# A change to a kernel

A Trainium2 kernel in Tile. Each change is traced through the code before it is run; then its result is given, and at the end why.

## The inputs

From the reference program:

~~~python
D_MODEL = 1024
BATCH = 1
SEQ = 256
DEPTH = 2
HEAD_DIM = 64
N_HEADS_TOTAL = D_MODEL // HEAD_DIM
N_HEADS_FOX = N_HEADS_TOTAL // 2
N_HEADS_SB = N_HEADS_TOTAL - N_HEADS_FOX
N_HEADS_SWA = N_HEADS_TOTAL
N_KV_SWA = max(1, N_HEADS_SWA // 8)
WINDOW = 128
Q_BLOCK = 128
ROPE_THETA = 500000.0
ROPE_DIM = HEAD_DIM // 4
D_FF = ((8 * D_MODEL // 3 + 127) // 128) * 128
N_EXPERTS = 8
TOP_K = 2
D_FF_EXPERT = 7 * D_MODEL // 2
D_PLE = 256
LN_EPS = 1e-5
N_EVEN = (DEPTH + 1) // 2
N_ODD = DEPTH // 2
DEEPNORM_ALPHA = (2.0 * DEPTH) ** 0.25
DEEPNORM_BETA = (8.0 * DEPTH) ** -0.25
FOX_W = N_HEADS_FOX * HEAD_DIM
SB_W = N_HEADS_SB * HEAD_DIM
AB_IN = 3 * FOX_W + N_HEADS_FOX + 3 * SB_W
AB_SPLITS = [FOX_W, 2 * FOX_W, 3 * FOX_W, 3 * FOX_W + N_HEADS_FOX,
             3 * FOX_W + N_HEADS_FOX + SB_W, 3 * FOX_W + N_HEADS_FOX + 2 * SB_W]
SWA_IN = (N_HEADS_SWA + 2 * N_KV_SWA) * HEAD_DIM
kernel_name = 'fox_stickbreak_swa_sink_moe_deepnorm_ple'
def setup_inputs(seed: int = 0) -> dict:
    key = jax.random.key(seed)
    ks = jax.random.split(key, 20)
    nrm = lambda k, shape, s: jax.random.normal(k, shape, F32) * s
    return {
        'x': nrm(ks[0], (BATCH, SEQ, D_MODEL), 1.0),
        'p': nrm(ks[1], (DEPTH, BATCH, SEQ, D_PLE), 1.0),
        'ln_mix_g': 1.0 + nrm(ks[2], (DEPTH, D_MODEL), 0.02),
        'ln_mix_b': nrm(ks[3], (DEPTH, D_MODEL), 0.02),
        'ln_ffn_g': 1.0 + nrm(ks[4], (DEPTH, D_MODEL), 0.02),
        'ln_ffn_b': nrm(ks[5], (DEPTH, D_MODEL), 0.02),
        'ab_w_in': nrm(ks[6], (N_EVEN, D_MODEL, AB_IN), D_MODEL ** -0.5),
        'ab_b_f': jax.random.uniform(ks[7], (N_EVEN, N_HEADS_FOX), F32, 1.0, 5.0),
        'ab_w_out': nrm(ks[8], (N_EVEN, FOX_W + SB_W, D_MODEL), (FOX_W + SB_W) ** -0.5 * DEEPNORM_BETA),
        'c_w_qkv': nrm(ks[9], (N_ODD, D_MODEL, SWA_IN), D_MODEL ** -0.5),
        'c_sinks': nrm(ks[10], (N_ODD, N_HEADS_SWA), 1.0),
        'c_w_out': nrm(ks[11], (N_ODD, N_HEADS_SWA * HEAD_DIM, D_MODEL), (N_HEADS_SWA * HEAD_DIM) ** -0.5 * DEEPNORM_BETA),
        'ffn_w_gate_up': nrm(ks[12], (N_EVEN, D_MODEL, 2 * D_FF), D_MODEL ** -0.5),
        'ffn_w_down': nrm(ks[13], (N_EVEN, D_FF, D_MODEL), D_FF ** -0.5 * DEEPNORM_BETA),
        'router_w': nrm(ks[14], (N_ODD, D_MODEL, N_EXPERTS), D_MODEL ** -0.5),
        'router_b': nrm(ks[15], (N_ODD, N_EXPERTS), 0.01),
        'moe_w_gate_up': nrm(ks[16], (N_ODD, N_EXPERTS, D_MODEL, 2 * D_FF_EXPERT), D_MODEL ** -0.5),
        'moe_w_down': nrm(ks[17], (N_ODD, N_EXPERTS, D_FF_EXPERT, D_MODEL), D_FF_EXPERT ** -0.5 * DEEPNORM_BETA),
        'ple_w_gate': nrm(ks[18], (DEPTH, D_MODEL, D_MODEL), D_MODEL ** -0.5),
        'ple_w_proj': nrm(ks[19], (DEPTH, D_PLE, D_MODEL), D_PLE ** -0.5 * 0.5),
    }
def setup_inputs(seed=0):
    import zlib
    import numpy as np
    out = dict(_drawn_inputs(seed))
    spreads = {}
    factors = {'c_sinks': 6.513, 'router_b': 7.297}
    for name, (base, spread) in spreads.items():
        noise = np.random.default_rng([zlib.crc32(name.encode()), seed]).standard_normal(out[name].shape)
        drawn = base * np.exp(spread * noise) if base else spread * noise
        out[name] = __import__('jax').numpy.asarray(drawn.astype(out[name].dtype))
    for name, factor in factors.items():
        out[name] = (out[name] * factor).astype(out[name].dtype)
    return out
~~~

## The kernel

This version passes the check below. Parts that the changes do not touch are left out, as marked.

~~~python
import functools
from types import SimpleNamespace
import numpy as np
from contextlib import ExitStack, contextmanager, nullcontext
import concourse.bass as bass
import concourse.tile as tile
from concourse import mybir
from concourse._compat import with_exitstack
F32 = mybir.dt.float32
F32R = mybir.dt.float32r
BF16 = mybir.dt.bfloat16
I32 = mybir.dt.int32
AF = mybir.ActivationFunctionType
ALU = mybir.AluOpType
AX = mybir.AxisListType
P = 128
S = 256
D = 1024
NB = S // P
DFF = 2816
NE = 8
FE = 3584
FQ = 1024
NEG = -1.0e30
# ... lines 25 to 31 stand in the diff
    c = np.zeros((P, C_END), np.float32)
    i = np.arange(P)
    row, col = i[:, None], i[None, :]
    c[:, C_ID:C_ID + P] = row == col
    causal = np.where(col <= row, 0.0, NEG)
    c[:, C_FOX + P:C_FOX + 2 * P] = causal
    c[:, C_SWA:C_SWA + P] = np.where(col > row, 0.0, NEG)
    c[:, C_SWA + P:C_SWA + 2 * P] = causal
    c[:, C_SBM:C_SBM + P] = row < col
    c[:, C_SBB:C_SBB + P] = np.where(row < col, 0.0, NEG)
    c[:, C_NTRI:C_NTRI + P] = np.where(row >= col, -1.0, 0.0)
    c[:, C_TRI:C_TRI + P] = row <= col
    c[:, C_IOTA:C_IOTA + P] = col
    inv = (np.float32(500000.0) ** (-np.arange(8, dtype=np.float32) * np.float32(2.0) / np.float32(16.0))).astype(np.float32)
    for b in range(NB):
        ang = ((b * P + i).astype(np.float32)[:, None] * inv[None, :]).astype(np.float32)
        co, si = np.cos(ang), np.sin(ang)
        c[:, C_ROPE + 32 * b:C_ROPE + 32 * (b + 1)] = np.concatenate([co, co, -si, si], axis=1)
    c[:, C_E8:C_E8 + 8] = (i % 32)[:, None] == np.arange(8)[None, :]
# ... lines 51 to 56 stand in the diff
          ab_b_f, ab_w_out, c_w_qkv, c_sinks, c_w_out, ffn_w_gate_up, ffn_w_down, router_w, router_b,
          moe_w_gate_up, moe_w_down, ple_w_gate, ple_w_proj, out):
    nc = tc.nc
    class Engine:
        kept = False
        def __init__(self, eng):
            self.eng, self.last = eng, None
        def __getattr__(self, name):
            def issue(*args, **kw):
                with after(self.last if Engine.kept else None):
                    self.last = getattr(self.eng, name)(*args, **kw)
                return self.last
            return issue
    @contextmanager
    def in_order():
        for eng in (V, A, T, G):
            eng.last = None
# ... lines 74 to 76 left out
    def after(ins):
        return tc.issue_after(ins.ins) if ins else nullcontext()
    V, A, T, G = (Engine(eng) for eng in (nc.vector, nc.scalar, nc.tensor, nc.gpsimd))
    def pool(name, bufs=1, **kw):
        return tc.tile_pool(name=name, bufs=bufs, **kw)
    cp = ctx.enter_context(pool("cp"))
    big = ctx.enter_context(pool("big"))
# ... lines 84 to 91 left out
    LOOK, LOOKD = 3, 1
    KT = 2
# ... lines 94 to 98 left out
    def acc():
        return psA.tile([P, 512], F32, tag="acc", name="acc")
    def mis():
        return psM.tile([P, 512], F32, tag="mis", name="mis")
    def small(cols, name, bufs=2, dt=F32):
        return sm.tile([P, cols], dt, tag=name, name=name, bufs=bufs)
    def xtile():
        return big.tile([P, D], F32, tag="x", name="x", bufs=2)
    A.preload_act_table_set("natural_log_exp_and_others")
    c = cp.tile([P, C_ATT], F32, name="c")
    A.dma_start(c[:, :P], cst[:, :P])
    xs = [xtile() for _ in range(NB)]
    def load_x(b):
        for n in range(2):
            nc.sync.dma_start(xs[b][:, 512 * n:512 * (n + 1)], x[0, b * P:(b + 1) * P, 512 * n:512 * (n + 1)])
    w_first = [rawp.tile([P, 2048], F32, tag="raw", name="raw", bufs=7) for _ in range(2)]
# ... lines 115 to 117 left out
    nc.sync.dma_start(xs[0][:, :512], x[0, 0:P, :512])
    load_first(0)
    nc.sync.dma_start(xs[0][:, 512:], x[0, 0:P, 512:])
    for k in range(1, 4):
        load_first(k)
    load_first(4, 4)
    ident = c[:, C_ID:C_ID + P]
    rw = cp.tile([P, 8, NE], F32, name="rw")
    identR = cp.tile([P, P], F32R, name="identR")
# ... lines 127 to 135 stand in the diff
        with after(afterL):
            return h, (eng or V).tensor_tensor(dstL, src, dstH, op=ALU.subtract)
    def rawtile(dt=F32):
        return rawp.tile([P, 2048], dt, tag="raw", name="raw", bufs=7)
    def gemm(hl, lhs, nk, w, col0, width, accs, seg=4, kh=2, korder=None, loaded=None, raws=None):
        segs = []
        k0 = 0
        while k0 < nk:
            n = min(4, nk - k0) if nk - k0 > seg else nk - k0
            segs.append((k0, n))
            k0 += n
        for k0, kn in segs:
            parts = {}
            for r0 in range(k0, k0 + kn, 4):
                rn = min(4, k0 + kn - r0)
                if raws:
                    raw = raws[r0 // 4]
# ... lines 153 to 158 left out
                step = 1 if raws and r0 == 0 else kh
# ... lines 160 to 175 left out
    def gemm_full(hl, lhs, nk, w, seg=8, kh=2, korder=None):
        accs = [[None, None] for _ in range(NB)]
        for n in range(2):
            ac = [acc() for _ in range(NB)]
# ... lines 180 to 184 left out
    def tr4(src, n=4):
        ps = mis()
        for i in range(n):
            turned[0] = T.transpose(ps[:, i * P:(i + 1) * P], src[:, i * P:(i + 1) * P], ident)
        return ps
    def xTtile():
        return big.tile([P, 2, 8, P], F32R, tag="xT", name="xT", bufs=2)
    def tsplit(src, dst, n=8):
        for c0 in range(0, n, 4):
            m = min(4, n - c0)
            ps = tr4(src[:, c0 * P:(c0 + m) * P], m)
            pv = ps[:, :m * P].rearrange("p (k t) -> p k t", t=P)
            last = split(dst[:, 0, c0:c0 + m, :], dst[:, 1, c0:c0 + m, :], pv)
        return last
# ... lines 199 to 206 left out
    def ln(z, o, g, bt, st=None):
        if st is None:
            st = small(12, "st")
# ... lines 210 to 215 left out
        rs = small(1, "rs")
        G.tensor_tensor(rs, ve, mhalf, op=ALU.pow)
        for n in range(2):
            sl = slice(512 * n, 512 * (n + 1))
            V.scalar_tensor_tensor(o[:, sl], z[:, sl], mv[:, 0:1], g[:, sl], op0=ALU.subtract, op1=ALU.mult)
            last = V.scalar_tensor_tensor(o[:, sl], o[:, sl], rs, bt[:, sl], op0=ALU.mult, op1=ALU.add)
        return last
    def resid_ln(b, xo, accs, g, bt):
        st = small(12, "st")
# ... lines 225 to 233 left out
    def norm_steps(src, dst, g, bt, xT):
        st, mv, ve, rs = ([small(m, name) for b in range(NB)]
# ... lines 236 to 249 left out
        def turn(b, n):
# ... lines 251 to 264 left out
    def p_prep(layer, hl, pt, pT):
# ... lines 266 to 271 left out
        HL = [[hl.tile([P, HLW], F32R, tag=tag, name=tag) for tag in "HL"] for k in range(2)]
# ... lines 273 to 275 left out
    def p_part(prep, b, n, ac):
        pT, HL = prep
        for k in range(2):
            for j, (a, w) in enumerate(((0, 0), (0, 1), (1, 0))):
                T.matmul(ac, pT[b][:, a, k, :], HL[k][w][:, 512 * n:512 * (n + 1)],
                         start=(k == 0 and j == 0), stop=(k == 1 and j == 2))
        return ac
# ... lines 283 to 293 left out
    def ple_out(b, xt, accs, pp, wp, dst, tag="sg"):
        for n in range(2):
            sl = slice(512 * n, 512 * (n + 1))
# ... lines 297 to 300 left out
    def soft_a(ps, masks, init, sink, wp):
# ... lines 302 to 309 left out
        if sink is not None:
            es = small(2, "es", 4)
# ... lines 312 to 328 left out
    def tm_to_T(accb, b, dst, scale, wp, rope=None):
# ... lines 330 to 336 left out
        ps = tr4(t)
        V.tensor_copy(dst[:, :, b * P:(b + 1) * P], ps.rearrange("p (k t) -> p k t", t=P))
    xT = [xTtile()]
# ... lines 340 to 352 left out
    with pool("hl0", 5, side="right") as hl, ExitStack() as es0:
# ... lines 354 to 363 left out
        at = es1.enter_context(pool("at0", 1, reuse_waits="tile"))
# ... lines 365 to 379 left out
        def qk_group(col, dst, scale, seg=4, loaded=None, raws=None):
# ... lines 381 to 387 left out
        def sb_a(t):
            r2 = []
            for par in range(2):
# ... lines 391 to 393 left out
                T.matmul(ps[:, 256:384], sk[r, t, 128:256], sq[r, t, 128:256], start=False, stop=True,
                         skip_group_check=True)
# ... lines 396 to 405 left out
        def sb_b(t, r2):
# ... lines 407 to 417 left out
            po = r2[0][0]
# ... lines 419 to 436 left out
        def fox_b(t, r2):
            ws = [soft_b(ps, e, at) for ps, e in r2]
            po = r2[0][0]
# ... lines 440 to 465 left out
        A.activation(t1, t1, AF.Exp, scale=-1.0)
        A.activation(t1, t1, AF.Ln, bias=1.0)
        lf = at.tile([P, NB, 8], F32, name="lf")
        V.scalar_tensor_tensor(lf, fa, 0.0, t1, op0=ALU.min, op1=ALU.subtract)
# ... lines 470 to 501 left out
        xT = [xTtile() for b in range(NB)]
        lx = lhs_tok(xT)
        wgu = ffn_w_gate_up[0]
# ... lines 505 to 511 left out
        raws = [rawtile() for k0 in (0, 4)]
# ... lines 513 to 560 left out
        with pool("ff", 1, reuse_waits="tile") as ff:
            hTs = []
            for f0 in range(0, DFF, 512):
# ... lines 564 to 569 left out
                hT = ff.tile([P, 2, 4, S], F32R, tag="hT", name="hT", bufs=6)
# ... lines 571 to 579 left out
            pt = ff.tile([P, NB, 256], F32, tag="hT", name="pt", bufs=6)
            pT = ff.tile([P, NB, 2, 2, P], F32R, tag="hT", name="pT", bufs=6)
            pacc = p_proj(0, hl, [pt[:, b] for b in range(NB)], [pT[:, b] for b in range(NB)])
            xs = [resid_ln(b, xs[b], accs[b], g, bt) for b in range(NB)]
        with pool("pl", 1, reuse_waits="tile") as pl:
            xT = to_xT(xs)
# ... lines 586 to 590 left out
        with pool("at1", 1, reuse_waits="tile") as at:
            xT = to_xT(xs)
# ... lines 593 to 627 left out
            def swa_a(t):
                kv = t // 4
                r2 = []
                for par in range(2):
# ... lines 632 to 636 left out
                    r2.append((ps, soft_a(ps, swam, nsink[:, h:h + 1], sink_bc[:, h:h + 1], at)))
                return r2
            def swa_b(t, r2):
                ws = [soft_b(ps, e, at) for ps, e in r2]
                po = r2[0][0]
                for par in range(2):
                    pv(po, par, [vv[:, 0], vv[:, 1]], 64 * (t // 4), ws[par])
                split(oT[:, 0, t, :], oT[:, 1, t, :], po[:, :S])
# ... lines 645 to 653 left out
            accs = [acc() for _ in range(NB)]
            gemm(hl, lx, 8, w_in, 512, 512, accs)
            for b in range(NB):
                tm_to_T(accs[b], b, qT[:, 4:8, :], 0.125, at, rope)
            swa(range(4, 8))
            g, bt = lnp(ln_mix_g[1:2, :], ln_mix_b[1:2, :])
            accs = gemm_full(hl, lambda b, a, k: oT[:, a, k, b * P:(b + 1) * P], 8, c_w_out[0])
# ... lines 661 to 666 stand in the diff
    turn = [0]
    def ringtile(dt=F32):
        i = TURNS[turn[0] % len(TURNS)]
        turn[0] += 1
        if i != "p":
            return ring.tile([P, 2048], dt, tag="raw" + i, name="raw", bufs=1)
        return rawtile(dt)
    [ring.tile([P, 2048], F32, tag="raw%d" % i, name="raw", bufs=1) for i in range(RB)]
    iota = c[:, C_IOTA:C_IOTA + P]
    lt = c[:, C_LT:C_LT + 64].rearrange("p (j i) -> p j i", i=NE)
    mask = cp.tile([P, NB, NE], F32, name="mask")
    maskB = cp.tile([P, NB, NE], BF16, name="maskB")
    order = cp.tile([P, NB, NE], F32, name="order")
    gate = cp.tile([P, NB, NE], F32, name="gate")
# ... lines 681 to 686 stand in the diff
        return V.tensor_scalar(pm_first[b][:, 0, :], iota, rank[:, b, 0:1], mask[:, b, 0:1], op0=ALU.is_equal, op1=ALU.mult)
    def gather_first(b):
        for k in range(8):
            T.matmul(first[k // 4][:, (k % 4) * P:(k % 4 + 1) * P], xs[b][:, k * P:(k + 1) * P], pm_first[b][:, 0, :],
                     start=(b == 0 and k % 4 == 0), stop=(b == NB - 1), skip_group_check=True)
    made = [None]
    def wsplit(src, n, *after, eng=None):
        H = hl.tile([P, HLW], F32R, tag="H", name="H")[:, :n]
        L = hl.tile([P, HLW], F32R, tag="L", name="L")[:, :n]
        made[0] = split(H, L, src, *after, eng=eng)
        return H, L
    cols = [slice(FQ * q, min(FQ * (q + 1), FE)) for q in range(4)]
    chunks = [(c_.stop - c_.start) // P for c_ in cols]
    def fetch_(dst, src):
# ... lines 701 to 708 stand in the diff
        if tag == "raw":
            t = ringtile()
        elif tag == "lng":
            t = [big.tile([P, D], F32, tag=g, name="raw0", bufs=1) for g in ("lng", "lnb")]
        elif tag == "xlo":
            t = [moe.tile([P, D], F32, tag="xlo", name="raw0", bufs=2) for g in range(2)]
        elif tag == "h":
            t = [moe.tile([P, FQ], F32, tag=g, name="raw0", bufs=1) for g in ("h", "ys")]
        else:
            t = moe.tile([P, 2048], F32, tag="hT", name="raw0", bufs=1)
        if isinstance(t, list):
            for s in range(2):
                load_gu(t[s], 0, i // 8, i % 8, s)
        else:
            load_gu(t.rearrange("p (s n) -> p s n", s=2), 0, i // 8, i % 8)
            t = [t[:, FQ * s:FQ * (s + 1)] for s in range(2)]
        ahead[divmod(i, 8)] = t
    def early(i, afterH, afterL):
        prepared[0, 0, i // 2, i % 2] = wsplit(ahead[0, i // 2][i % 2], FQ, afterH, afterL)
        return made[0]
    prepared = {}
    for b in range(NB):
        t = big.tile([P, 2, 8, P], F32, tag="xT", name="xTf", bufs=2)
        for k0 in range(0, 8, 4):
# ... lines 733 to 735 left out
        ps = mis()
# ... lines 737 to 743 left out
    for b in range(NB):
        ps = lps[b]
# ... lines 746 to 750 left out
        gt = small(128, "gt", 1).rearrange("p (j s i) -> p j s i", s=2, i=NE)
# ... lines 752 to 757 left out
        ps = mis()
# ... lines 759 to 761 left out
        placed.append(place_first(b))
        gather_first(b)
        if b:
            for i in range(1, EARLY):
                ready = early(i, turned_in[1], placed[1])
                if i < EARLYL:
                    readyL = ready[1]
    pt1 = big.tile([P, NB, 256], F32, tag="xT", name="pt1", bufs=2)
    nc.sync.dma_start(pt1, p[1, 0].rearrange("(b p) n -> p b n", p=P))
    accx = xs
    @contextmanager
    def after_gather():
        with tc.issue_after(moved[0].ins), tc.issue_after(moved[1].ins):
            yield
    def keep_x():
        with after_gather():
            for b in range(NB):
                xHL.append((big.tile([P, D], F32R, tag="lng" if b == 0 else "lnb", name="xhi", bufs=1),
                            moe.tile([P, D], F32R, tag="xlo", name="xlo", bufs=2)))
                split(*xHL[b], xs[b], eng=G)
                A.mul(xs[b], xs[b], ALPHA)
    def gates():
        with after_gather():
# ... lines 785 to 792 stand in the diff
                    V.tensor_scalar(oh[:, NE * r:NE * (r + 1)], order[:, b, :], float(r), None, op0=ALU.is_equal)
                pr = small(2 * NE, "pr")
                for r in range(2):
                    V.tensor_tensor(pr[:, NE * r:NE * (r + 1)], oh[:, NE * r:NE * (r + 1)], lgs[b], op=ALU.mult)
                m = small(2, "m")
                V.tensor_reduce(m, pr.rearrange("p (r e) -> p r e", e=NE), axis=AX.X, op=ALU.add)
                gg = small(2, "gg")
                V.tensor_tensor(gg[:, 0:1], m[:, 1:2], m[:, 0:1], op=ALU.subtract)
                A.activation(gg[:, 0:1], gg[:, 0:1], AF.Exp)
                V.tensor_scalar(gg[:, 1:2], gg[:, 0:1], 1.0, None, op0=ALU.add)
                V.reciprocal(gg[:, 1:2], gg[:, 1:2])
                V.tensor_tensor(gg[:, 0:1], gg[:, 0:1], gg[:, 1:2], op=ALU.mult)
# ... lines 805 to 812 stand in the diff
                items += [(e, q, k, s) for k in range(8) for s in range(2 if q < 3 else 1)]
                if e or q:
                    items += [(e - (q == 0), (q - 1) % 4, k) for k in range(chunks[q - 1])]
        items += [(NE - 1, 3, k) for k in range(chunks[3])]
        used, passed = [0], [None]
        def fetch(e, q, k, s=None):
# ... lines 819 to 845 stand in the diff
                    split_[it] = prepared.pop(it, None) or fetch(*it)
        def weights(*it):
            assert items[used[0]] == it
# ... lines 849 to 895 stand in the diff
            for k in range(8):
                for s in range(nn):
                    H, L = weights(e, q, k, s)
                    for n in range(2):
                        sl = slice(512 * n, 512 * (n + 1))
                        for j, (a, W) in enumerate(((0, H), (0, L), (1, H))):
                            mm = T.matmul(ac[2 * s + n], xg[:, a, k, :], W[:, sl],
                                          start=(k == 0 and j == 0), stop=(k == 7 and j == 2))
                if k in hooks:
                    hooks[k](mm)
            emit(LOOK)
            h = moe.tile([P, FQ], F32, tag="h", name="h", bufs=1)
            with tc.issue_after(made[0][0].ins) if LOOK else nullcontext():
                for n in range(nn):
                    sl = slice(512 * n, 512 * (n + 1))
                    A.activation(h[:, sl], ac[n], AF.Silu)
# ... lines 912 to 917 stand in the diff
                hT = moe.tile([P, 2, 8, P], F32R, tag="hT", name="hT", bufs=1)
            with tc.issue_after(passed[0].ins) if passed[0] else nullcontext():
# ... lines 920 to 925 stand in the diff
            hT = st[e]["hT%d" % q]
            held = 2 if e == NE - 1 and q == 3 else 1
            for k0 in range(0, chunks[q], held):
                W_ = [weights(e, q, k) for k in range(k0, k0 + held)]
                for n in range(2):
                    sl = slice(512 * n, 512 * (n + 1))
                    for k in range(k0, k0 + held):
                        H, L = W_[k - k0]
                        for j, (a, W) in enumerate(((0, H), (0, L), (1, H))):
                            mm = T.matmul(y[n], hT[:, a, k, :], W[:, sl], start=(q == 0 and k == 0 and j == 0),
                                          stop=(q == 3 and k == chunks[3] - 1 and j == 2))
                if k == min(KT, chunks[q] - 1):
# ... lines 938 to 945 stand in the diff
                        T.matmul(ps[:, b * P:(b + 1) * P], st[e]["pm"][b],
                                 ident if st[e]["pm"][b].dtype == F32 else identR, start=True, stop=True)
# ... lines 948 to 953 stand in the diff
                        po = mis()
                        with tc.issue_after(after.ins):
                            for a in range(2):
                                T.matmul(po, st[e]["pT"][:, b, :], ys[:, a], start=(a == 0), stop=(a == 1))
                        add(e, b, n, po)
                return go
# ... lines 960 to 979 stand in the diff
                    down(e, q - 1)
                elif e:
                    down(e - 1, 3)
                if q == 3 and e % 2 and e + 1 < NE:
                    gather(e + 1)
# ... lines 985 to 998 stand in the diff
            nc.sync.dma_start(gb[:, D:], ln_ffn_b[1:2, :].broadcast_to([P, D]))
            g, bt = gb[:, :D], gb[:, D:]
            w = ple_w_gate[1].rearrange("(k p) n -> p k n", p=P)
            raws = []
            for n in range(2):
                for k0 in (0, 4):
                    raws.append(ringtile())
                    nc.sync.dma_start(raws[-1].rearrange("p (k n) -> p k n", n=512),
                                      w[:, k0:k0 + 4, 512 * n:512 * (n + 1)])
            pp = ringtile().rearrange("p (b n) -> p b n", b=NB)
# ... lines 1009 to 1022 stand in the diff
                        T.matmul(pos[b, n], pT[:, b, :], ys0[:, a], start=(a == 0), stop=(a == 1))
            def take(b, n):
# ... lines 1025 to 1031 stand in the diff
                G.tensor_tensor(pHL[k][1][:, half[n]], pw[:, D * k:D * (k + 1)][:, half[n]], pHL[k][0][:, half[n]],
                                op=ALU.subtract)
            def w_src(i):
                return raws[i // 2][:, D * (i % 2):D * (i % 2 + 1)]
            def w_high(i):
                if i < 2:
                    H, L = (hl.tile([P, HLW], F32R, tag=tag, name=tag) for tag in "HL")
                else:
                    t = ringtile(F32R)
                    H, L = t[:, :D], t[:, D:]
                w_hl.append((H, L))
                HL[i // 4].extend((H[:, half[j]], L[:, half[j]]) for j in range(2))
                A.copy(H, w_src(i))
            def w_low(i, eng):
                eng.tensor_tensor(w_hl[i][1], w_src(i), w_hl[i][0], op=ALU.subtract)
            w_hl = []
            HH, LH, HL_ = (0, 0), (1, 0), (0, 1)
            def product(ac, b, n, sl, *runs):
                for (a, v), ks in runs:
                    for k in ks:
                        done[b, n, sl.start] = i = done.get((b, n, sl.start), 0) + 1
                        T.matmul(ac[:, sl], xT[b][:, a, k, :], HL[n][k][v][:, sl], start=(i == 1), stop=(i == 24))
            done = {}
            FIRST, LAST, ALL = range(4), range(4, 8), range(8)
            def ple(b, n, ac, sl):
                o = slice(512 * n + sl.start, 512 * n + sl.stop)
                sg = moe.tile([P, 512], F32, tag=("h", "ys")[len(sgs) % 2], name="sg", bufs=1)[:, sl]
                sgs.append(sg)
                A.activation(sg, ac[:, sl], AF.Sigmoid)
                V.tensor_tensor(sg, sg, pp[:, b, o], op=ALU.mult)
                V.tensor_tensor(x2[b][:, o], x2[b][:, o], sg, op=ALU.add)
                nc.sync.dma_start(out[0, b * P:(b + 1) * P, o], x2[b][:, o])
# ... lines 1064 to 1071 stand in the diff
                    for n in range(2):
                        place(b, n)
                pw_low(0, 1)
                for n in range(2):
                    take(0, n)
                do.spread(0)
# ... lines 1078 to 1087 left out
                w_low(0, G)
                w_low(1, G)
                project(0, 1)
                for n in range(2):
                    do.turn(0, n)
# ... lines 1093 to 1115 left out
                w_low(5, G)
                w_high(6)
                w_high(7)
                acs[0, 1] = acc()
                product(acs[0, 1], 0, 1, full, (HH, ALL), (LH, ALL))
                for n in range(2):
                    do.turn(1, n)
# ... lines 1123 to 1125 left out
                w_low(6, G)
# ... lines 1127 to 1129 left out
                acs[1, 0] = acc()
                product(acs[1, 0], 1, 0, full, (HH, ALL), (HL_, ALL))
                product(acs[0, 1], 0, 1, full, (HL_, LAST))
                ple(0, 1, acs[0, 1], full)
                product(acs[1, 0], 1, 0, full, (LH, ALL))
                ple(1, 0, acs[1, 0], full)
                c0 = 0
                for m in NLAST:
                    ac = acc()
# ... lines 1139 to 1149 stand in the diff
def kernel(**inputs):
    import concourse.bacc as bacc
    from concourse.bass_utils import run_bass_kernel_spmd
    nc = bacc.Bacc("TRN2", target_bir_lowering=False, num_devices=1, dynamic_dma_scratch_size=SCRATCH)
    arrays = {"in_cst": shape_constants()}
    for n in _INS:
        arrays["in_" + n] = np.ascontiguousarray(inputs[n])
    args = {n[3:]: nc.dram_tensor(n, a.shape, mybir.dt.from_np(a.dtype), kind="ExternalInput").ap()
            for n, a in arrays.items()}
    args["out"] = nc.dram_tensor("out", (1, S, D), F32, kind="ExternalOutput").ap()
# ... lines 1160 to 1163 left out
~~~

## The check

Each version is built for the chip and then run in the instruction-level simulator with its race detector on. The run must end, and the outputs must be finite and agree with the reference within bounds. A version can fail by a data race, a semaphore race, a deadlock, NaN or inf, wrong values, a read of memory that it has not written, or a refusal by the build. The simulator fills memory that was never written with NaN and refuses most reads of bytes that still belong to an earlier tile. Tile gives a tile its slot at its first write; tiles of one tag take their slots in the order in which the code first writes them, while other ready work may be reordered; a deadlock over slots is found when the kernel is built.

## Change 1, to the kernel above

~~~diff
--- before.py
+++ after.py
@@ -25,7 +25,11 @@
 ALPHA = 4.0 ** 0.25
 EPS = 1e-5
 SCRATCH = 1024
-C_ID, C_IOTA, C_LT, C_RC, C_ATT = 0, 128, 256, 320, 328
+SORTED = (0, 5, 1, 2, 6, 3, 4, 7)
+LIGHT = (0, 1, 0, 0, 1, 0, 0, 1)
+N_HEAVY = 5
+CL = 64
+C_ID, C_IOTA, C_LT, C_RC, C_SR, C_LA, C_ATT = 0, 128, 256, 320, 328, 336, 344
 C_FOX, C_SWA, C_SBM, C_SBB, C_NTRI, C_TRI, C_ROPE, C_E8, C_END = (
     C_ATT + o for o in (0, 256, 512, 640, 768, 896, 1024, 1088, 1096))
 def shape_constants():
@@ -51,6 +55,8 @@
     e = np.arange(NE)
     c[0:8, C_RC:C_RC + 8] = np.eye(8)
     c[:, C_LT:C_LT + 64] = (e[None, :] < e[:, None]).reshape(-1)
+    c[:, C_SR:C_SR + 8] = SORTED
+    c[:, C_LA:C_LA + 8] = np.array(LIGHT) * (P - CL)
     return c
 @with_exitstack
 def trunk(ctx: ExitStack, tc: tile.TileContext, cst, x, p, ln_mix_g, ln_mix_b, ln_ffn_g, ln_ffn_b, ab_w_in,
@@ -127,9 +133,6 @@
     triB = cp.tile([P, P], BF16, name="triB")
     onesB = cp.tile([P, P], BF16, name="onesB")
     V.memset(onesB, 1.0)
-    lgT = cp.tile([64, P], F32, name="lgT")
-    V.memset(lgT, 0.0)
-    V.memset(lgT[32:33, :], 1.0)
     def split(dstH, dstL, src, afterH=None, afterL=None, eng=None):
         with after(afterH):
             h = A.copy(dstH, src)
@@ -661,6 +664,9 @@
             xs = [resid_ln(b, xs[b], accs[b], g, bt) for b in range(NB)]
         es0.close()
         moe = ctx.enter_context(pool("moe", 1, reuse_waits="tile"))
+        lgT = moe.tile([64, P], F32, tag="pTe", name="lgT", bufs=1)
+        V.memset(lgT, 0.0)
+        V.memset(lgT[32:33, :], 1.0)
         pm_first = [moe.tile([P, 2, P], F32, tag="pm%d" % b, name="pm", bufs=2) for b in range(NB)]
     hl = ctx.enter_context(pool("hl1", HLB, side="right", reuse_waits="tile"))
     ring = ctx.enter_context(pool("ring", 1, side="right", reuse_waits="tile")) if RB else None
@@ -681,6 +687,11 @@
     rank = cp.tile([P, NB, NE], F32, name="rank")
     cnt = cp.tile([P, 1], F32, name="cnt")
     cnti = cp.tile([P, 1], I32, name="cnti")
+    idi = cp.tile([P, NE], I32, name="idi")
+    off = cp.tile([P, NE], F32, name="off")
+    maskT = cp.tile([P, NB, NE], F32, name="maskT")
+    rankT = cp.tile([P, NB, NE], F32, name="rankT")
+    gateT = cp.tile([P, NB, NE], F32, name="gateT")
     lgs, xHL, turned_in, lps, placed, moved = [], [], [], [], [], []
     first = [acc() for _ in range(2)]
     def place_first(b):
@@ -701,8 +712,17 @@
         with after(queued[0]):
             queued[0] = nc.sync.dma_start(dst, src)
     queued = [None]
-    def load_gu(dst, e, q, k, s=slice(0, 2)):
-        wgu = moe_w_gate_up[0, e].rearrange("(k p) (s n) -> p k s n", p=P, s=2)
+    ids = {}
+    def of_turn(w, e, static):
+        if static or e == 0:
+            return w[0, e]
+        if not ids:
+            for i in range(1, NE):
+                with after(queued[0]):
+                    ids[i] = nc.values_load(idi[0:1, i:i + 1], engines=[mybir.EngineType.SP], min_val=0, max_val=NE - 1)
+        return w[0, bass.ds(ids[e], 1)].rearrange("o d f -> (o d) f")
+    def load_gu(dst, e, q, k, s=slice(0, 2), static=False):
+        wgu = of_turn(moe_w_gate_up, e, static).rearrange("(k p) (s n) -> p k s n", p=P, s=2)
         fetch_(dst, wgu[:, k, s, cols[q]])
     ahead = {}
     for i, tag in AHEAD:
@@ -785,8 +805,7 @@
             ps = mis()
             for b in range(NB):
                 T.matmul(ps[:, 0:NE], onesB, maskB[:, b, :], start=(b == 0), stop=(b == NB - 1))
-            V.tensor_reduce(cnt, ps[:, 0:NE], axis=AX.X, op=ALU.max)
-            V.tensor_copy(cnti, cnt)
+            arrange(ps[:, 0:NE])
             for b in range(NB):
                 oh = small(2 * NE, "oh")
                 for r in range(2):
@@ -805,8 +824,47 @@
                 V.tensor_scalar(gate[:, b, :], oh[:, 0:NE], gg[:, 1:2], None, op0=ALU.mult)
                 V.scalar_tensor_tensor(gate[:, b, :], oh[:, NE:2 * NE], gg[:, 0:1], gate[:, b, :],
                                        op0=ALU.mult, op1=ALU.add)
-    def experts(slot0, finish):
+            by_turn(gateT, gate)
+    def square(name):
+        return small(128, name, 1)[:, :NE * NE].rearrange("p (i e) -> p i e", e=NE)
+    def across(a):
+        return a[:, None, :].to_broadcast([P, NE, NE])
+    def down_(a):
+        return a[:, :, None].to_broadcast([P, NE, NE])
+    turns = []
+    def by_turn(dst, src):
+        for b in range(NB):
+            t = square("gt")
+            V.tensor_tensor(t, across(src[:, b, :]), turns[0], op=ALU.mult)
+            V.tensor_reduce(dst[:, b, :], t, axis=AX.X, op=ALU.add)
+    def arrange(counts):
+        cn, key, pos, idf, ct = (small(NE, n, 1) for n in ("cn", "key", "pos", "idf", "ct"))
+        V.tensor_copy(cn, counts)
+        V.scalar_tensor_tensor(key, cn, 16.0, iota[:, 0:NE], op0=ALU.mult, op1=ALU.subtract)
+        V.memset(key[:, 0:1], 1.0e6)
+        t = square("gt")
+        V.tensor_tensor(t, across(key), down_(key), op=ALU.is_gt)
+        V.tensor_reduce(pos, t, axis=AX.X, op=ALU.add)
+        turns.append(cp.tile([P, NE, NE], F32, name="turn"))
+        V.tensor_tensor(turns[0], across(pos), down_(c[:, C_SR:C_SR + NE]), op=ALU.is_equal)
+        t = square("gt")
+        V.tensor_tensor(t, across(iota[:, 0:NE]), turns[0], op=ALU.mult)
+        V.tensor_reduce(idf, t, axis=AX.X, op=ALU.add)
+        V.tensor_copy(idi, idf)
+        by_turn(maskT, mask)
+        by_turn(rankT, rank)
+        t = square("gt")
+        V.tensor_tensor(t, across(cn), turns[0], op=ALU.mult)
+        V.tensor_reduce(ct, t, axis=AX.X, op=ALU.add)
+        V.tensor_tensor(ct, ct, c[:, C_LA:C_LA + NE], op=ALU.add)
+        V.tensor_reduce(cnt, ct, axis=AX.X, op=ALU.max)
+        V.tensor_copy(cnti, cnt)
+        V.tensor_scalar(off, pos, N_HEAVY - 0.5, None, op0=ALU.is_lt)
+        V.tensor_scalar(off, off, float(P - CL), float(CL), op0=ALU.mult, op1=ALU.add)
+    def experts(rest, finish):
         st = {}
+        light = (0,) * NE if rest else LIGHT
+        mask_, rank_, gate_ = (mask, rank, gate) if rest else (maskT, rankT, gateT)
         items, raws, split_ = [], {}, {}
         for e in range(NE):
             for q in range(4):
@@ -819,27 +877,29 @@
             if s is None:
                 if k % 2 == 0:
                     raws[0] = raw = ringtile()
-                    wd = moe_w_down[0, e].rearrange("(k p) n -> p k n", p=P)
+                    wd = of_turn(moe_w_down, e, rest).rearrange("(k p) n -> p k n", p=P)
                     step = 1 if e == NE - 1 and q == 3 and k == 2 else 2
                     for i in range(0, 2, step):
                         fetch_(raw[:, D * i:D * (i + step)].rearrange("p (k n) -> p k n", n=D),
                                wd[:, 8 * q + k + i:8 * q + k + i + step, :])
-                return wsplit(raws[0][:, D * (k % 2):D * (k % 2 + 1)], D)
+                return parts(e, raws[0][:, D * (k % 2):D * (k % 2 + 1)], D)
             if q == 3:
                 if k % 2 == 0:
                     raws[2] = t = ringtile()
                     for i in range(2):
-                        load_gu(t[:, D * i:D * (i + 1)].rearrange("p (s n) -> p s n", s=2), e, q, k + i)
-                return wsplit(raws[2][:, D * (k % 2):D * (k % 2 + 1)], D)
+                        load_gu(t[:, D * i:D * (i + 1)].rearrange("p (s n) -> p s n", s=2), e, q, k + i, static=rest)
+                return parts(e, raws[2][:, D * (k % 2):D * (k % 2 + 1)], D)
             if s == 0:
-                raws[2] = ahead.pop((q, k), None) if slot0 == 0 and e == 0 else None
+                raws[2] = ahead.pop((q, k), None) if not rest and e == 0 else None
                 if raws[2] is None:
                     t = ringtile()
-                    load_gu(t.rearrange("p (s n) -> p s n", s=2), e, q, k)
+                    load_gu(t.rearrange("p (s n) -> p s n", s=2), e, q, k, static=rest)
                     raws[2] = [t[:, FQ * s:FQ * (s + 1)] for s in range(2)]
-            hold = slot0 == 0 and e == 0 and q == 0 and k < 6
+            hold = not rest and e == 0 and q == 0 and k < 6
             with after_gather() if hold else nullcontext():
-                return wsplit(raws[2][s], FQ)
+                return parts(e, raws[2][s], FQ)
+        def parts(e, src, n):
+            return src if light[e] else wsplit(src, n)
         def emit(n):
             for it in items[used[0]:used[0] + n]:
                 if it not in split_:
@@ -849,47 +909,120 @@
             emit(1)
             used[0] += 1
             return split_.pop(it)
-        def places(e0, n, dt):
-            pm = []
-            for b in range(NB):
-                t = moe.tile([P, 2, P], dt, tag="pm%d" % b, name="pm", bufs=2)[:, :n, :]
-                for i in range(n):
-                    rk = rank[:, b, e0 + i:e0 + i + 1]
-                    if slot0:
-                        rs = small(1, "rk")
-                        V.tensor_scalar(rs, rk, -float(slot0), None, op0=ALU.add)
-                        rk = rs
-                    G.tensor_scalar(t[:, i, :], iota, rk, mask[:, b, e0 + i:e0 + i + 1], op0=ALU.is_equal, op1=ALU.mult)
-                pm.append(t)
-            return pm
-        def gather1(e):
-            pm = places(e, 1, F32) if e else pm_first
+        def place_of(dst, e, b, n=P):
+            rk = (rank if e == 0 else rank_)[:, b, e:e + 1]
+            if rest:
+                rs = small(1, "rk")
+                V.tensor_tensor(rs, rk, off[:, e:e + 1], op=ALU.subtract)
+                rk = rs
+            G.tensor_scalar(dst, iota[:, :n], rk, mask_[:, b, e:e + 1], op0=ALU.is_equal, op1=ALU.mult)
+        def pmtile(b, dt):
+            return moe.tile([P, 3 * P], dt, tag="pm%d" % b, name="pm", bufs=2)
+        def gather_first_turn():
             xg = xTtile()
             for k0 in range(0, 8, 4):
-                ps = mis() if e else first[k0 // 4]
-                for k in range(4 if e else 0):
+                moved = split(xg[:, 0, k0:k0 + 4, :], xg[:, 1, k0:k0 + 4, :],
+                              first[k0 // 4].rearrange("p (k t) -> p k t", t=P), ready[0], readyL)
+            st[0] = dict(xg=xg, pm=[t[:, 0, :] for t in pm_first])
+            return moved
+        def lighttile():
+            return big.tile([P, 8, CL], F32, tag="xT", name="xL", bufs=2)
+        def gather1(e):
+            pm = []
+            for b in range(NB):
+                t = pmtile(b, F32)
+                for i in range(2):
+                    place_of(t[:, CL * i:CL * (i + 1)], e, b, CL)
+                pm.append(t)
+            xg = lighttile()
+            for k0 in range(0, 8, 4):
+                ps = mis()
+                for k in range(4):
                     for b in range(NB):
-                        T.matmul(ps[:, k * P:(k + 1) * P], xs[b][:, (k0 + k) * P:(k0 + k + 1) * P], pm[b][:, 0, :],
+                        T.matmul(ps[:, k * CL:(k + 1) * CL], xs[b][:, (k0 + k) * P:(k0 + k + 1) * P], pm[b][:, :CL],
                                  start=(b == 0), stop=(b == NB - 1))
-                moved = split(xg[:, 0, k0:k0 + 4, :], xg[:, 1, k0:k0 + 4, :], ps.rearrange("p (k t) -> p k t", t=P),
-                              None if e else ready[0], None if e else readyL)
-            st[e] = dict(xg=xg, pm=[t[:, 0, :] for t in pm])
-            return moved
+                A.copy(xg[:, k0:k0 + 4, :], ps[:, :4 * CL].rearrange("p (k t) -> p k t", t=CL))
+            st[e] = dict(xg=xg, pm=[t[:, :P] for t in pm])
         def gather(e0):
-            pm = places(e0, 2, F32R)
-            xg = [xTtile(), xTtile()]
+            es = sorted((e0, e0 + 1), key=lambda e: light[e])
+            mixed = light[es[1]]
+            pm = []
+            for b in range(NB):
+                t = pmtile(b, F32R)
+                place_of(t[:, :P], es[0], b)
+                if mixed:
+                    for i in range(2):
+                        place_of(t[:, P + CL * i:P + CL * (i + 1)], es[1], b, CL)
+                    place_of(t[:, 2 * P:], es[0], b)
+                else:
+                    place_of(t[:, P:2 * P], es[1], b)
+                pm.append(t)
+            xg = [lighttile() if light[e] else xTtile() for e in es]
+            runs = ((slice(0, P + CL), slice(0, P + CL)), (slice(P + CL, 3 * P), slice(P, 2 * P + CL))) if mixed else \
+                ((slice(0, 2 * P), slice(0, 2 * P)), (slice(0, 2 * P), slice(2 * P, 4 * P)))
             for k in range(8):
                 ps = mis()
-                for a in range(2):
+                for a, (cs, os) in enumerate(runs):
                     for b in range(NB):
-                        T.matmul(ps[:, S * a:S * (a + 1)], xHL[b][a][:, k * P:(k + 1) * P],
-                                 pm[b].rearrange("p e t -> p (e t)"), start=(b == 0), stop=(b == NB - 1))
-                pv_ = ps.rearrange("p (a e t) -> p a e t", a=2, e=2)
-                for i in range(2):
-                    A.copy(xg[i][:, :, k, :], pv_[:, :, i, :])
-            for i in range(2):
-                st[e0 + i] = dict(xg=xg[i], pm=[t[:, i, :] for t in pm])
+                        T.matmul(ps[:, os], xHL[b][a][:, k * P:(k + 1) * P], pm[b][:, cs],
+                                 start=(b == 0 and (a == 0 or not mixed)), stop=(b == NB - 1), skip_group_check=bool(mixed))
+                if mixed:
+                    A.copy(xg[0][:, :, k, :], ps[:, :3 * P].rearrange("p (a t) -> p a t", a=2)[:, :, :P])
+                    A.copy(xg[1][:, k, :], ps[:, P:P + CL])
+                else:
+                    pv_ = ps.rearrange("p (a e t) -> p a e t", a=2, e=2)
+                    for i in range(2):
+                        A.copy(xg[i][:, :, k, :], pv_[:, :, i, :])
+            for i, e in enumerate(es):
+                st[e] = dict(xg=xg[i], pm=[t[:, P * i:P * (i + 1)] for t in pm])
+        def light_gate_up(e, q, hooks):
+            xg = st[e]["xg"]
+            w = 128 * chunks[q] // 2
+            ac = [acc() for _ in range(2)]
+            for k in range(8):
+                if q < 3:
+                    W = [weights(e, q, k, s) for s in range(2)]
+                else:
+                    t = weights(e, q, k, 0)
+                    W = [t[:, :2 * w], t[:, 2 * w:]]
+                for s in range(2):
+                    for n in range(2):
+                        mm = T.matmul(ac[s][CL * n:CL * (n + 1), :w], xg[:, k, :], W[s][:, w * n:w * (n + 1)],
+                                      start=(k == 0), stop=(k == 7))
+                if k in hooks:
+                    hooks[k](mm)
+            emit(LOOK)
+            h = moe.tile([P, FQ], F32, tag="h", name="h", bufs=1)
+            A.activation(h[:, :w], ac[0][:, :w], AF.Silu)
+            V.tensor_tensor(h[:, :w], h[:, :w], ac[1][:, :w], op=ALU.mult)
+            st[e]["h%d" % q] = h
+        def light_trans(e, q):
+            m = chunks[q] // 2
+            last = e == NE - 1 and q == 3
+            if last:
+                hT = ringtile()[:, :8 * CL].rearrange("p (c j t) -> p c j t", c=2, t=CL)
+            else:
+                hT = moe.tile([P, 2, 4, CL], F32, tag="hT", name="hTl", bufs=1)
+            with tc.issue_after(passed[0].ins) if passed[0] else nullcontext():
+                ps = tr4(st[e]["h%d" % q], m)
+            A.copy(hT[:, :, :m, :].rearrange("p c j t -> p j c t"),
+                   ps[:, :m * P].rearrange("p (j c t) -> p j c t", c=2, t=CL))
+            st[e]["hT%d" % q] = hT
+        def light_down(e, q):
+            if q == 0:
+                st[e]["y"] = mis()
+            y, hT = st[e]["y"], st[e]["hT%d" % q]
+            for k in range(chunks[q]):
+                W = weights(e, q, k)
+                for n in range(2):
+                    mm = T.matmul(y[CL * n:CL * (n + 1), :], hT[:, k // (chunks[q] // 2), k % (chunks[q] // 2), :],
+                                  W[:, 512 * n:512 * (n + 1)], start=(q == 0 and k == 0), stop=(q == 3 and k == chunks[3] - 1))
+                if k == min(KT, chunks[q] - 1):
+                    passed[0] = mm
+            emit(LOOKD)
         def gate_up(e, q, hooks={}):
+            if light[e]:
+                return light_gate_up(e, q, hooks)
             xg = st[e]["xg"]
             nn = chunks[q] // 4
             ac = [acc() for _ in range(2 * nn)]
@@ -912,6 +1045,8 @@
                     V.tensor_tensor(h[:, sl], h[:, sl], ac[nn + n], op=ALU.mult)
             st[e]["h%d" % q] = h
         def trans(e, q):
+            if light[e]:
+                return light_trans(e, q)
             if e == NE - 1 and q == 3:
                 hT = ringtile(F32R).rearrange("p (a k t) -> p a k t", a=2, k=8)
             else:
@@ -920,6 +1055,8 @@
                 tsplit(st[e]["h%d" % q], hT, chunks[q])
             st[e]["hT%d" % q] = hT
         def down(e, q):
+            if light[e]:
+                return light_down(e, q)
             if q == 0:
                 st[e]["y"] = [mis(), mis()]
             y = st[e]["y"]
@@ -938,8 +1075,8 @@
                     passed[0] = mm
             emit(LOOKD)
         def scatter(e):
-            def turn_back(after, dt=F32R):
-                pT = st[e]["pT"] = moe.tile([P, NB, P], dt, tag="pTe", name="pTe", bufs=1)
+            def turn_back(after):
+                pT = st[e]["pT"] = moe.tile([P, NB, P], F32 if light[e] else F32R, tag="pTe", name="pTe", bufs=1)
                 ps = mis()
                 with tc.issue_after(after.ins) if after else nullcontext():
                     for b in range(NB):
@@ -948,6 +1085,17 @@
                 A.copy(pT, ps[:, :S].rearrange("p (b t) -> p b t", b=NB))
             def half(n):
                 def go(after):
+                    if light[e]:
+                        if n == 0:
+                            st[e]["ys"] = moe.tile([P, 512], F32, tag="ys", name="ysl", bufs=1)
+                            A.copy(st[e]["ys"], st[e]["y"])
+                        for b in range(NB):
+                            po = mis()
+                            with tc.issue_after(after.ins):
+                                side = slice(CL * n, CL * (n + 1))
+                                T.matmul(po, st[e]["pT"][side, b, :], st[e]["ys"][side, :], start=True, stop=True)
+                            add(e, b, n, po)
+                        return
                     ys = moe.tile([P, 2, 512], F32R, tag="ys", name="ys", bufs=1)
                     split(ys[:, 0], ys[:, 1], st[e]["y"][n])
                     for b in range(NB):
@@ -960,20 +1108,20 @@
             return turn_back, half(0), half(1)
         def add(e, b, n, po):
             sl = slice(512 * n, 512 * (n + 1))
-            return V.scalar_tensor_tensor(accx[b][:, sl], po, gate[:, b, e:e + 1], accx[b][:, sl],
+            return V.scalar_tensor_tensor(accx[b][:, sl], po, gate_[:, b, e:e + 1], accx[b][:, sl],
                                    op0=ALU.mult, op1=ALU.add)
-        if slot0:
+        if rest:
             queued[0] = None
             gather(0)
         else:
-            moved.extend(gather1(0))
+            moved.extend(gather_first_turn())
         for e in range(NE):
             for q in range(4):
                 gate_up(e, q, dict(zip(SC, scatter(e - 1))) if q == 1 and e else {})
-                if slot0 == 0 and e == 0 and q == 0:
+                if not rest and e == 0 and q == 0:
                     gates()
                     turn_p()
-                if slot0 == 0 and e == 0 and q == 2:
+                if not rest and e == 0 and q == 2:
                     gather1(1)
                     keep_x()
                 if q:
@@ -985,14 +1133,14 @@
                 trans(e, q)
         scatter(NE - 1)[0](None)
         down(NE - 1, 3)
-        finish(st[NE - 1]["y"], st[NE - 1]["pT"], functools.partial(add, NE - 1))
-    pT1 = moe.tile([P, NB, 2, 2, P], F32R, name="pT1")
+        finish(st[NE - 1]["y"], st[NE - 1]["pT"], functools.partial(add, NE - 1), light[NE - 1])
+    pT1 = moe.tile([P, NB, 2, P], F32, name="pT1")
     def turn_p():
         for b in range(NB):
-            tsplit(pt1[:, b], pT1[:, b], 2)
-    def tail(slot0):
+            A.copy(pT1[:, b], tr4(pt1[:, b], 2)[:, :2 * P].rearrange("p (k t) -> p k t", t=P))
+    def tail(rest):
         HL, sgs = [[], []], []
-        def finish(y, pT, add):
+        def finish(y, pT, add, light):
             pw, gb = ringtile(), ringtile()
             nc.sync.dma_start(pw.rearrange("p (k n) -> p k n", n=D), ple_w_proj[1].rearrange("(k p) n -> p k n", p=P))
             nc.sync.dma_start(gb[:, :D], ln_ffn_g[1:2, :].broadcast_to([P, D]))
@@ -1009,14 +1157,23 @@
             x2t = moe.tile([P, NB, D], F32, tag="hT", name="x2", bufs=1)
             x2 = [x2t[:, b, :] for b in range(NB)]
             xT = [xTtile() for b in range(NB)]
-            ys0 = moe.tile([P, 2, 512], F32R, tag="ys", name="ys", bufs=1)
-            ys1 = moe.tile([P, 512], F32, tag="h", name="ys1", bufs=1)
+            if light:
+                ysl = moe.tile([P, 512], F32, tag="ys", name="ysl", bufs=1)
+            else:
+                ys0 = moe.tile([P, 2, 512], F32R, tag="ys", name="ys", bufs=1)
+                ys1 = moe.tile([P, 512], F32, tag="h", name="ys1", bufs=1)
             pHL = [[hl.tile([P, HLW], F32R, tag=tag, name=tag) for tag in "HL"] for k in range(2)]
             do = norm_steps(accx, x2, g, bt, xT)
             pos, pps = {}, {}
+            pTs = ringtile(F32R)[:, :8 * P].rearrange("p (b a k t) -> p b a k t", b=NB, a=2, k=2)
+            for b in range(NB):
+                split(pTs[:, b, 0], pTs[:, b, 1], pT1[:, b], eng=G)
             def place(b, n):
                 pos[b, n] = acc()
-                if n:
+                if light:
+                    side = slice(CL * n, CL * (n + 1))
+                    T.matmul(pos[b, n], pT[side, b, :], ysl[side, :], start=True, stop=True)
+                elif n:
                     T.matmul(pos[b, n], pT.bitcast(F32)[:, b, :], ys1, start=True, stop=True)
                 else:
                     for a in range(2):
@@ -1025,7 +1182,7 @@
                 add(b, n, pos[b, n])
                 do.stats(b, n)
             def project(b, n):
-                pps[b, n] = p_part(([pT1[:, i] for i in range(NB)], pHL), b, n, mis())
+                pps[b, n] = p_part(([pTs[:, i] for i in range(NB)], pHL), b, n, mis())
             def keep_p(b, n):
                 A.copy(pp[:, b, half[n]], pps[b, n])
             def pw_low(k, n):
@@ -1064,8 +1221,11 @@
             with in_order():
                 for k in range(2):
                     V.tensor_copy(pHL[k][0], pw[:, D * k:D * (k + 1)])
-                split(ys0[:, 0], ys0[:, 1], y[0])
-                A.copy(ys1, y[1])
+                if light:
+                    A.copy(ysl, y)
+                else:
+                    split(ys0[:, 0], ys0[:, 1], y[0])
+                    A.copy(ys1, y[1])
                 pw_low(0, 0)
                 pw_low(1, 0)
                 for b in range(NB):
@@ -1139,11 +1299,11 @@
                     product(ac, 1, 1, slice(c0, c0 + m), (HH, ALL), (HL_, ALL), (LH, ALL))
                     ple(1, 1, ac, slice(c0, c0 + m))
                     c0 += m
-        experts(slot0, finish)
-    tail(0)
-    top = nc.values_load(cnti[0:1, 0:1], min_val=0, max_val=S)
+        experts(rest, finish)
+    tail(False)
+    top = nc.values_load(cnti[0:1, 0:1], min_val=0, max_val=S + P - CL)
     with tc.If(top > P):
-        tail(P)
+        tail(True)
 _INS = ['x', 'p', 'ln_mix_g', 'ln_mix_b', 'ln_ffn_g', 'ln_ffn_b', 'ab_w_in', 'ab_b_f', 'ab_w_out', 'c_w_qkv',
         'c_sinks', 'c_w_out', 'ffn_w_gate_up', 'ffn_w_down', 'router_w', 'router_b', 'moe_w_gate_up',
         'moe_w_down', 'ple_w_gate', 'ple_w_proj']
~~~

### Trace

1. Hunks in order.
 - Constants: `SORTED`, `LIGHT`, `N_HEAVY`, `CL`; `C_ATT` 328 → 344; 16 new columns of `c`.
 - `lgT` moves from `cp` to `moe`, tag "pTe".
 - New `cp` tiles `idi, off, maskT, rankT, gateT, turn`.
 - `of_turn` loads expert numbers into SP registers; `load_gu` and `wd` use them.
 - `arrange` and `by_turn` sort experts by count inside `gates()`.
 - `experts(rest, ...)`: light weights skip `wsplit`; `pm` tiles go to `[P, 3*P]`; mixed `gather`; light versions of gate/up, trans, down and scatter.
 - `pT1` is F32 and half as large; `finish` adds ring tile `pTs` and a light branch; the limit is `S + P - CL`.

2. Constants. `C_LA + 8` = 344 = `C_ATT`, and the later offsets are relative to it. `c` is `[P, C_ATT]`, so `c[:, C_SR:C_SR+8]` lies inside it. The DMA that fills columns past 128 is in left-out lines; whether it uses `C_ATT` is not shown.

3. Does `lgT` meet a live tile in "pTe"? Its memsets come before the router code. The next "pTe" tile is `pT` in `turn_back`, first reached at e=1, q=1, well after the logits. The memset start partitions 0 and 32 are unchanged. Closed by `gate_up(e, q, dict(...) if q == 1 and e else {})`.

4. Space per partition. In `cp`: `c` +64, `idi` 32, `off` 32, three tiles of 64, `turn` 256, less `lgT` 512: +64 bytes. `sm` gains five 32-byte tags. In `moe`, two pm tags × 2 bufs × 512 = +2048; `pT1` falls from 4096 to 2048. The net is about +224 bytes before padding, and the total cannot be formed.

5. `arrange`. `key = 16*cn - e` is distinct for every expert, and `key[:, 0:1]` = 1e6. `t[i,e] = key[e] > key[i]`, reduced over e, gives the descending position; expert 0 gets 0. `turn[i,e] = pos[e] == SORTED[i]`. Turn 0 is position 0, expert 0, as `pm_first` and `ahead` require. Turns 1, 4, 7 hold positions 5, 6, 7, exactly where `LIGHT` is 1. `idf` is a sum of one integer, exact in fp32, then cast into `idi`. All of it is VectorE; only `cn` reads PSUM, one input. Each "gt" square is consumed by its reduce before the next is written on the same engine.

6. Overflow. `ct` adds 64 to light counts, so `cnt > 128` means heavy > 128 or light > 64. `off` is indexed by expert: `pos < 4.5` gives 64+64 = 128, otherwise 64. Can a light expert exceed 64+128 = 192? Positions 1 to 5 sum to at most 512 assignments, so position 5 is at most 102. Heavy is at most 256 = 128+128. `max_val` 320 covers `ct`. The second pass uses static experts with `mask, rank, gate` and `rank - off`: each remaining token is placed once.

7. Are `idi` and the registers ready? `if static or e == 0` returns before loading. The first e=1 item follows the e=0 q=3 gate items in `items`; lookahead is 3, so it is fetched after `gate_up(0, 0)`, and `gates()` is traced right after that call. Read follows write in trace. Could SP stall in a cycle? The load waits on `idi`, which waits on counts, `moved` and the sort; none needs an e=1 DMA. The earlier SP DMAs all belong to e=0. The register is then an operand of the later DMAs. The DMA is on SP; a run-time index in HBM is a plain copy with a contiguous last dim after `"o d f -> (o d) f"`, with shape [1024, 7168] as before for gate/up. `ids` is not used inside the If, since `static=rest`.

8. Weight shapes in the light path. q<3: `w` = 512, `W[s]` is 1024 wide. q=3: chunks 4, `w` = 256, `t` is [gate 512 | up 512], and `t[:, :2*w]` is the gate. `weights(e,q,k,s)` order matches `items`. The raw slot is now held until its matmul; DMAs are issued in consumption order, so each slot waits only on an earlier matmul.

9. PSUM in `light_gate_up`: two groups are open in one bank, rows 0–63 and 64–127. Does the second `start` clear the first? The Trainium skill's PSUM page makes the zero region bank × written quadrants, and groups in different quadrants are independent: quadrants 0–1 against 2–3. The two writes are different column tiles of the same rows, which that page allows in one bank. The same holds for `y` in `light_down`. Whether the group check counts partitions is not shown; the groups occupy disjoint partitions.

10. Layout. `h[64c+t, j*128+p]` is the value for token t, column `c*w + j*128 + p`. `tr4(h, m)` reads m*128 = `w` columns, all written. ps is `(j c t)`, copied to `hT[p,c,j,t]`. Down chunk k uses c = k//m, j = k%m: for k=5, m=4, c=1, j=1, column 512+128. Correct; for q=3, k=3, m=2: c=1, j=1, also correct. The last `hT` from a ring tile is 512 columns = 2·4·64.

11. Mixed gather for (4,5): sorted by light gives es = [5,4]; (6,7) gives [6,7]; (2,3) is unmixed. pm columns: heavy 0–127, light 128–191 and 192–255, heavy 256–383. Run a=0 writes ps 0–191; run a=1 takes pm 192–383 into ps 128–319. Does the a=1 write to 192–319, with `start=False`, add onto stale data? `start` at a=0, b=0 clears the whole bank's bits, so columns 192–319 are clear and b=0 overwrites there, b=1 adds. Columns 128–191 have bits set, so xlo adds to xhi. The heavy copy views 384 as 2×192 and takes the first 128 of each: 0–127 and 192–319. The light copy is 128–191. All written, and the check is skipped explicitly.

12. Slots. pm, bufs 2: `pm_first`, e=1, (2,3), (4,5), (6,7). (2,3) is written at e=1 q=3 after `scatter(0)` at e=1 q=1; (4,5) at e=3 q=3 after `scatter(1)`. xT, bufs 2: `pt1`, xg0, then the light xg1 takes `pt1`'s slot after `turn_p`, traced earlier at q=0. Each pair is gathered after the odd expert's q=3 gate_up. No cycle shows.

13. Scatter. The light pm has two copies of 64, so `pT` rows 0–63 and 64–127 are the same selection. `pT[side]` and `ys[side]` start on the same partition, 0 or 64. Row tiles of n=0 and n=1 write separate `mis` tiles. `y` rows 0–63 are output columns 0–511, the rest 512–1023, matching `add(e, b, n, po)`. dtype: with F32R pm, `identR` is selected; the e=1 pm is F32 and takes `ident`; the light `pT` and `ys` are both F32. `gateT` is written at the end of `gates()`, before any add.

14. `finish`. light[7] is 1 in the first pass: `ysl` holds `y`, and `place` uses the F32 pair. `pTs` is written by `split(..., eng=G)` from SBUF `pT1`, which `turn_p` filled, before `project` reads it; GpSimd touches no PSUM there. It adds one ring tile, so `w_high` tiles shift by one. Could one fall on a slot whose last reader comes later in the ordered A stream? `TURNS` and `RB` are left out, so this cannot be settled; fourteen tiles are drawn against seven plus the ring slots. The second pass draws the same set, with `pT1` unchanged.

15. Weighing. No printed line gives wrong values, an unwritten read or an unordered pair. The riskiest new access is the accumulation into ps columns 128–319 without `start`, closed by `start=(b == 0 and (a == 0 or not mixed))`. What remains open is the fill of `c`, the ring shift from `pTs`, the small space growth and the group check's treatment of half-bank groups. The forecast is a pass.

Verdict before the run: it passes the check (chance of passing: 77 in 100).

### Result

The version passed the check. It also gave the right result on a Trainium2 chip.

## Why change 1 passed

A near version deadlocked:

~~~text
DeadlockException: Deadlock detected!
Tile hTl_10597 (needed by I-10601, InstTensorCopy from kernel.py::73) is waiting for a slot of tag 'xlo' of pool 'moe' (bufs=2); all of that tag's slots are held by xlo_4819, xlo_4824.
If the tiles on a line above must be live at the same time, raise bufs= for their tag or give some of them another tag.
  line 1317, in kernel: with tile.TileContext(nc) as tc:
~~~

From that version to this one:

~~~diff
--- before.py
+++ after.py
@@ -1000,5 +1000,8 @@
             m = chunks[q] // 2
             last = e == NE - 1 and q == 3
-            hT = moe.tile([P, 2, 4, CL], F32, tag="xlo" if last else "hT", name="hTl", bufs=2 if last else 1)
+            if last:
+                hT = ringtile()[:, :8 * CL].rearrange("p (c j t) -> p c j t", c=2, t=CL)
+            else:
+                hT = moe.tile([P, 2, 4, CL], F32, tag="hT", name="hTl", bufs=1)
             with tc.issue_after(passed[0].ins) if passed[0] else nullcontext():
                 ps = tr4(st[e]["h%d" % q], m)
~~~

The place that could most easily have broken is the slot for the last light `hT`, at expert turn 7 with q = 3. `light_trans` takes it with `hT = ringtile()[:, :8 * CL].rearrange("p (c j t) -> p c j t", c=2, t=CL)`.

The near version took it from tag "xlo". That tag has two slots, and both belong to the `xlo` tiles that `keep_x` puts into `xHL`. `gather` reads them through `xHL[b][a]`. After turn 7 they are still needed, because `tail(True)` starts with `gather(0)` on the same `xHL`.

That second pass is traced after the whole first pass, whose last down projection needs `hTl`. So `hTl` waits for slots that are released only after readers behind it. The message names the tag "xlo", `bufs=2`, the holders xlo_4819 and xlo_4824, and the waiter I-10601. That the blocking readers are those of the second pass is likely, read from the code.

The rule comes from the message and the Tile semantics: a tile waits until a slot of its own tag is free, and a slot is free only after its tile's accessors. The ring tags rotate through weight tiles; `TURNS` is left out, but the build found no deadlock, so the slot that the passing line gets waits on no reader behind it. Before the change, the heavy last `hT` also used `ringtile(F32R)`.

The near version gave no program. This version also gave the right result on a chip.

The trace in hindsight. Steps 9 to 13 decided it, closing layout, banks and most slots. The trace sized the last `hT` in step 10 ("512 columns = 2·4·64") but never asked which slot it waits for; step 12 followed only tags pm and xT, so the deadlock risk was not closed.

Step 7 is false in "The earlier SP DMAs all belong to e=0": SP also issues `nc.sync.dma_start(pt1, ...)` and the x loads. Step 8 is false in "each slot waits only on an earlier matmul": a slot last used by a heavy turn waits on the `wsplit` reads.

Steps 2, 4 and 14 rested on left-out lines: the fill of `c`, the space total, `TURNS` and `RB`. The pass settles those, and the half-bank groups of step 9.

To carry over. When a late temporary borrows another tag's slot, list every reader of the tiles now holding that tag, including a second pass traced later under `tc.If`; when all of that tag's slots are held by tiles with a reader that must run after the borrower, the build deadlocks.
